# A change to a kernel

A Trainium2 kernel in raw Bass. Each change is traced through the code before it is run; then its result is given, and at the end why.

## The inputs

From the reference program:

~~~python
D_MODEL = 1024
BATCH = 1
SEQ = 1024
DEPTH = 2
N_EVEN = (DEPTH + 1) // 2
N_ODD = DEPTH // 2
HEAD_DIM = 64
ATTN_HEADS = D_MODEL // (2 * HEAD_DIM)
ATTN_KV_HEADS = max(1, ATTN_HEADS // 4)
WINDOW = 128
ATTN_BLOCK = 128
SSM_D_INNER = D_MODEL // 2
SSM_HEAD_DIM = 64
SSM_HEADS = SSM_D_INNER // SSM_HEAD_DIM
SSM_GROUPS = 2
SSM_D_STATE = 128
SSM_CONV = 4
SSM_CHUNK = 128
SSM_CONV_CH = SSM_D_INNER + 2 * SSM_GROUPS * SSM_D_STATE
Q_COLS = ATTN_HEADS * HEAD_DIM
KV_COLS = ATTN_KV_HEADS * HEAD_DIM
MIX_WIDTH = Q_COLS + SSM_D_INNER
IN_COLS = Q_COLS + 2 * KV_COLS + SSM_D_INNER + SSM_CONV_CH + SSM_HEADS
CONV_CH = D_MODEL
CONV_KERNEL = 31
MOE_GROUPS = 4
MOE_EXPERTS_PER_GROUP = 8
MOE_EXPERTS = MOE_GROUPS * MOE_EXPERTS_PER_GROUP
MOE_TOP_K = 2
EXPERT_FF = D_MODEL // 2
MOE_BLOCK = 128
RMS_EPS = 1e-6
LN_EPS = 1e-5
kernel_name = 'hybrid_swa_ssd_conformer_hmoe'
~~~

The reference program's inputs, by name, type and shape:

~~~text
x: float32 [1, 1024, 1024]
mix_norm_g: float32 [1, 1024]
w_in: float32 [1, 1024, 2312]
q_norm_g: float32 [1, 64]
k_norm_g: float32 [1, 64]
attn_sinks: float32 [1, 8]
ssm_conv_w: float32 [1, 4, 1024]
ssm_conv_b: float32 [1, 1024]
ssm_dt_bias: float32 [1, 8]
ssm_a_log: float32 [1, 8]
ssm_d: float32 [1, 8]
ssm_out_norm_g: float32 [1, 512]
w_out: float32 [1, 1024, 1024]
conv_norm_g: float32 [1, 1024]
conv_w_pw1: float32 [1, 1024, 2048]
conv_b_pw1: float32 [1, 2048]
conv_w_dw: float32 [1, 31, 1024]
conv_b_dw: float32 [1, 1024]
conv_ln_g: float32 [1, 1024]
conv_ln_b: float32 [1, 1024]
conv_w_pw2: float32 [1, 1024, 1024]
conv_b_pw2: float32 [1, 1024]
moe_norm_g: float32 [2, 1024]
moe_w_group: float32 [2, 1024, 4]
moe_b_group: float32 [2, 4]
moe_w_expert: float32 [2, 1024, 32]
moe_b_expert: float32 [2, 4, 8]
moe_w_gate_up: float32 [2, 32, 1024, 1024]
moe_w_down: float32 [2, 32, 512, 1024]
~~~

## The kernel

This version passes the check below. Parts that the changes do not touch are left out, as marked.

~~~python
from contextlib import ExitStack
import math
import numpy as np
import concourse.bass as bass
import concourse.mybir as mybir
from concourse.alu_op_type import AluOpType as ALU
F32 = mybir.dt.float32
I32 = mybir.dt.int32
BF16 = mybir.dt.bfloat16
ACT = mybir.ActivationFunctionType
AX = mybir.AxisListType
P = 128
D = 1024
T = 1024
NT = T // P
KD = D // P
DH = 64
# ... lines 18 to 26 left out
TAPS = 31
HALO = TAPS - 1
CT = D // P
NG, EG = 4, 8
# ... lines 31 to 33 left out
NR = NG + NE
# ... lines 35 to 43 left out
LOGITS_EARLY = (0, 3)
# ... lines 45 to 54 left out
    def __init__(self, eng, sem, per=None):
        self.eng, self.sem, self.per, self.base, self.n = eng, sem, per, 0, 0
# ... lines 57 to 59 left out
        self.base, self.n = turn * self.per, 0
# ... lines 61 to 95 left out
            self.ident = sb("ident", [P, P])
# ... lines 97 to 99 left out
            self.ps = ctx.enter_context(nc.psum_tensor("ps", [P, 8, 512], F32))
# ... lines 101 to 108 left out
            self.w_router = [sb("w_router", [P, KD, NR])] * 2
# ... lines 110 to 112 left out
            self.m_ss, self.m_rstd = sb("m_ss", [P, NT]), sb("m_rstd", [P, NT])
            self.early_gu = sb("early_gu", [P, CT * (HALO + T)])
            self.early_wd = sb("early_wd", [P, KF * D])
            self.c_rows = sb("c_rows", [P, D // 2])
# ... lines 117 to 130 left out
def load_router(k, sp, n):
    I = k.i
# ... lines 133 to 139 left out
def mixer(k):
    nc, x, ident, upper, ones, mhalf, ps = k.nc, k.x, k.ident, k.upper, k.ones, k.mhalf, k.ps
    I = k.i
    G_IN, CONV_B, CONV_W, G_SSM, G_QK, ROWS = 0, 1, 2, 6, 7, 8
    with ExitStack() as ctx:
        sb = lambda name, shape, dt=F32: ctx.enter_context(nc.sbuf_tensor(name, shape, dt))
        sem = semaphores(nc, ctx)
# ... lines 147 to 150 left out
        par = sb("m_par", [P, KD, ROWS])
# ... lines 152 to 157 left out
        rstd = sb("rstd", [P, NT])
        hn = sb("hn", [P, D])
        hT = hn[:, :].rearrange("p (k t) -> p k t", k=KD)
# ... lines 161 to 202 left out
        yT = sb("m_yT", [P, KD, P])
# ... lines 204 to 217 left out
        pv_out, y_out, yT_ready, x_added = sem("pv_out"), sem("y_out"), sem("yT_ready"), sem("x_added")
# ... lines 219 to 229 left out
        tile_squared, tile_rstd = sem("tile_squared"), sem("tile_rstd")
# ... lines 231 to 476 left out
        def _(dve):
            def normalise(c, p):
                dve.tensor_scalar(hn[:, :].unsqueeze(1), x[:, at(c), :], rstd[:, at(c)], None, ALU.mult).then_inc(hn_ready, 1)
            def hT_evacuate(c, p):
                dve.wait_ge(hn_turned, c + 1)
                for half in range(2):
                    dve.tensor_tensor(hT[:, 4 * half:4 * half + 4, :], ps[:, TR + half, :].rearrange("p (k t) -> p k t", k=4),
                                      par[:, 4 * half:4 * half + 4, G_IN:G_IN + 1].to_broadcast([P, 4, P]), ALU.mult).then_inc(hT_ready, 1)
# ... lines 485 to 495 left out
            def convolve(c, p, half):
                dve.wait_ge(x0_out if half == 0 else x1_out, c + 1)
                tiles = range(4 * half, 4 * half + 4)
                for j in range(SCONV):
                    for t in tiles:
                        src, w = cb[:, t, j:j + P], par[:, t, CONV_W + j:CONV_W + j + 1]
                        if j == 0:
                            ins = dve.tensor_scalar(cv[:, t, :], src, w, par[:, t, CONV_B:CONV_B + 1], ALU.mult, ALU.add)
                        else:
                            ins = dve.scalar_tensor_tensor(out=cv[:, t, :], in0=src, scalar=w, in1=cv[:, t, :], op0=ALU.mult, op1=ALU.add)
                        ins.then_inc(conv_done, 1)
                    if j < SCONV - 1:
                        dve.wait_ge(conv_done, 32 * c + 16 * half + 4 * (j + 1))
# ... lines 509 to 556 left out
            def add_to_x(c):
                for half, bank in enumerate(out_banks(c)):
                    dve.wait_ge(o_done, 2 * c + half + 1)
                    dve.tensor_tensor(x[:, at(c), 512 * half:512 * half + 512], ps[:, bank:bank + 1, :],
                                      x[:, at(c), 512 * half:512 * half + 512], ALU.add).then_inc(x_added, 1)
# ... lines 562 to 803 left out
def moe(k, layer):
    nc, x, ident, upper, ones, mhalf, ps, I = k.nc, k.x, k.ident, k.upper, k.ones, k.mhalf, k.ps, k.i
    PAD = 1 << 16
    EARLY = LOGITS_EARLY[layer]
    w_router, b_router, g_moe, gates = k.w_router[layer], k.b_router[layer], k.g_moe[layer], k.gates
# ... lines 809 to 814 left out
    with ExitStack() as ctx:
        sb = lambda name, shape, dt=F32: ctx.enter_context(nc.sbuf_tensor(f"{name}{layer}", shape, dt))
        sem = semaphores(nc, ctx, str(layer))
# ... lines 818 to 837 left out
        ss, rstd = k.m_ss, k.m_rstd
# ... lines 839 to 856 left out
        M = early([P, 2, NT, NE], 1)
# ... lines 858 to 909 left out
        zeroed = sem("zeroed")
# ... lines 911 to 926 left out
        GATE, UP, DOWN = 2, 3, 4
# ... lines 928 to 1117 left out
        def _(pe):
# ... lines 1119 to 1124 left out
            def route(i):
                pe.wait_ge(x_copied, 2 * (i - EARLY) + 2)
                for j in range(KD):
                    mm = pe.matmul(ps[:, LOGITS, i * NR:(i + 1) * NR], xT[:, i % 2, j, :], w_router[:, j, :], start=(j == 0), stop=(j == KD - 1))
                mm.then_inc(routed, 1)
# ... lines 1130 to 1222 left out
        def _(dve):
# ... lines 1224 to 1252 left out
            for j in range(2):
# ... lines 1254 to 1258 left out
                ins = tt(M[:, j, :, :].rearrange("p i (g e) -> p i g e", g=NG), go[:].unsqueeze(3).to_broadcast([P, NT, NG, EG]),
                         met[:].unsqueeze(2).to_broadcast([P, NT, NG, EG]), ALU.mult)
                if j == 0:
                    ins.then_inc(dve_link, 1)
# ... lines 1263 to 1268 left out
            tt(ex[:], top[1][:], top[0][:], ALU.subtract).then_inc(ex_in, 1)
# ... lines 1270 to 1276 left out
            dve.wait_ge(dve_link, link.base + link.n)
# ... lines 1278 to 1281 left out
            for j in range(2):
                tt(R[:, NT * j:NT * j + NT, :], pos_row[:, :].unsqueeze(1).to_broadcast([P, NT, P]),
                   rank_sel[:, NT * j:NT * j + NT].unsqueeze(2).to_broadcast([P, NT, P]), ALU.is_equal).then_inc(rows_ready, 1)
# ... lines 1285 to 1298 left out
            for half in range(2):
                dve.tensor_copy(tabT_rows[:].rearrange("p b (g h t) -> p h b g t", h=2, t=TB // 2)[:, half, :, :, :],
                                ps[:, TABLE, half * P // 2:(half + 1) * P // 2].rearrange("p (b t) -> p b t", t=TB // 2).unsqueeze(2)
                                .to_broadcast([P, P // TB, 4, TB // 2])).then_inc(tab_ready, 1)
# ... lines 1303 to 1311 left out
            link(tt(cmp[:], eid[:, :].unsqueeze(2).to_broadcast([P, NE, NE]), place[:, :].unsqueeze(1).to_broadcast([P, NE, NE]), ALU.is_equal))
            dve.wait_ge(spread, 2)
            row_index(ps[:, TOTALS, FIXED:NE], FIXED, NE)
            link(tt(cmp[:], cmp[:], eid[:, :].unsqueeze(1).to_broadcast([P, NE, NE]), ALU.mult))
# ... lines 1316 to 1320 left out
            def xT_evacuate(p, tokens, out):
                for half in range(2):
                    tt(xT[:, p, 4 * half:4 * half + 4, 0:tokens], ps[:, TRN + half, :].rearrange("p (k t) -> p k t", k=4)[:, :, 0:tokens],
                       g_exp[:, 4 * half:4 * half + 4].unsqueeze(2).to_broadcast([P, 4, tokens]), ALU.mult).then_inc(out, 1)
# ... lines 1325 to 1344 left out
            def count_overflow():
# ... lines 1346 to 1352 left out
                link(tt(excess[:], counts, cap_e[:], ALU.subtract))
                link(ts(extra[:], excess[:], 0.0, None, ALU.is_gt))
                for j in range(1, T // P):
                    link(stt(out=extra[:], in0=excess[:], scalar=float(j * P), in1=extra[:], op0=ALU.is_gt, op1=ALU.add))
            def place_overflow():
                link(dve.tensor_tensor_scan(incl[:], one_row[:], extra[:], 0.0, ALU.mult, ALU.add))
                link(dve.tensor_copy(n_over[:], incl[:, NE - 1:NE]))
                link(tt(cmp[:], incl[:].unsqueeze(1).to_broadcast([P, MAX_OVER, NE]), eid[:].unsqueeze(2).to_broadcast([P, MAX_OVER, NE]), ALU.is_le))
# ... lines 1361 to 1363 left out
                link(tt(shift[:], incl[:], extra[:], ALU.subtract))
                link(stt(out=shift[:], in0=shift[:], scalar=float(P), in1=cap_e[:], op0=ALU.mult, op1=ALU.subtract))
# ... lines 1366 to 1389 left out
            def over(j):
                dve.wait_ge(o_idx, j * 16 + 16)
                ts(over_h[:], over_slot[:], float(T), float(-T), ALU.is_ge, ALU.mult).then_inc(o_index, 1)
# ... lines 1393 to 1406 left out
C_GAIN, C_BA, C_BG, C_BDW, C_LNG, C_LNB, C_ROWS = TAPS, TAPS + 1, TAPS + 2, TAPS + 3, TAPS + 4, TAPS + 5, TAPS + 6
def load_conformer_rows(k, sp):
    I = k.i
    for at0, name, n in ((0, "conv_w_dw", TAPS), (C_GAIN, "conv_norm_g", 1), (C_BA, "conv_b_pw1", 2),
                         (C_BDW, "conv_b_dw", 1), (C_LNG, "conv_ln_g", 1), (C_LNB, "conv_ln_b", 1)):
        src = I[name][0] if n == TAPS else I[name].rearrange("a (n d) -> (a n) d", d=D)
        for half in range(2):
# ... lines 1414 to 1482 stand in the diff
        def _(sp):
# ... lines 1484 to 1504 stand in the diff
            def turn_x(i):
                pe.wait_ge(scale_ready, i + 1)
                if i >= 2:
                    pe.wait_ge(hT_low, i - 1)
                    pe.wait_ge(hT_high, 4 * (i - 1))
                for j in range(KD):
# ... lines 1511 to 1544 stand in the diff
                    mm = pe.transpose(ps[:, TURN1 + j // 4, (j % 4) * P:(j % 4 + 1) * P], conv[:, j, i * P:(i + 1) * P], ident[:])
                mm.then_inc(turned1, 1)
            def turn_back(i):
# ... lines 1548 to 1570 stand in the diff
            pe.wait_ge(hT_low, HT)
            pe.wait_ge(hT_high, 4 * HT)
            project_gate(0)
# ... lines 1574 to 1637 stand in the diff
            def square(i):
                act.wait_ge(x_sum, 2 * i + 2)
                if i:
                    act.wait_ge(squared, i)
                act.activation(junk, x[:, i, :], ACT.Square, accum_out=ss[:, i:i + 1]).then_inc(squared, 1)
            def spread(i):
# ... lines 1644 to 1677 stand in the diff
                    act.wait_ge(turned2, i - 1)
                un = un_of(i)
                for half in range(2):
                    act.activation(un[:, 2 * half:2 * half + 2, :], ps[:, TURN1 + half, :].rearrange("p (a t) -> p a t", a=2), ACT.Identity,
                                   bias=nb[:, i:i + 1], scale=rs[:, i:i + 1]).then_inc(un_ready, 1)
            def silu(i):
                act.wait_ge(turned2, i + 1)
                if i >= 2:
                    act.wait_ge(pw2_done, 2 * i - 2)
                yT = yT_of(i)
# ... lines 1688 to 1737 stand in the diff
                pool.tensor_tensor(rstd[:, i:i + 1], ss[:, i:i + 1], mhalf[:, 0:1], ALU.pow).then_inc(rstd_ready, 1)
            pool.wait_ge(turned, NT)
            for i in range(NT):
                pool.dma_start(x[:, i, :], I["conv_b_pw2"][0, :].partition_broadcast(P), accum_op=ALU.add).then_inc(biased, 16)
            def layer_norm_row(i):
                pool.wait_ge(mv_ready, i + 1)
                link(pool.tensor_scalar(rs[:, i:i + 1], mv[:, i, 1:2], LN_EPS, None, ALU.add))
# ... lines 1745 to 1765 stand in the diff
            pool.tensor_tensor(k.m_rstd[:, 0:SQUARED_EARLY], k.m_ss[:, 0:SQUARED_EARLY], mhalf[:, 0:SQUARED_EARLY], ALU.pow).then_inc(tile_rstd, 1)
        @block.vector
        def _(dve):
            def combine(i):
                dve.wait_ge(y_loaded[i], 32)
                for j, rows_of in enumerate((y0, y1)):
                    if j:
                        dve.wait_ge(x_sum, 2 * i + 1)
                    dve.scalar_tensor_tensor(out=x[:, i, :], in0=rows_of[:, i, :], scalar=k.gates[:, j, i:i + 1], in1=x[:, i, :],
# ... lines 1775 to 1788 stand in the diff
                    dve.bn_stats(stats[:, i, half, :], ps[:, TURN1 + half, :]).then_inc(stats_ready, 1)
                dve.wait_ge(stats_ready, 2 * i + 2)
                dve.bn_aggr(mv[:, i, :], stats[:, i, :, :]).then_inc(mv_ready, 1)
# ... lines 1792 to 1854 stand in the diff
          "moe_norm_g", "moe_w_group", "moe_b_group", "moe_w_expert", "moe_b_expert", "moe_w_gate_up",
          "moe_w_down"]
def kernel(**inputs):
# ... lines 1858 to 1865 left out
    out = nc.dram_tensor("out", (1, T, D), F32, kind="ExternalOutput").ap()
# ... lines 1867 to 1869 left out
~~~

## The check

Each version is built for the chip and then run in the instruction-level simulator with its race detector on. The run must end, and the outputs must be finite and agree with the reference within bounds. A version can fail by a data race, a semaphore race, a deadlock, NaN or inf, wrong values, a read of memory that it has not written, or a refusal by the build. The simulator fills memory that was never written with NaN and refuses most reads of bytes that still belong to an earlier tile.

## Change 1, to the kernel above

~~~diff
--- before.py
+++ after.py
@@ -1414,69 +1414,81 @@
             sp.dma_start(k.c_rows[C_ROWS * half + at0:C_ROWS * half + at0 + n, :], src[:, D // 2 * half:D // 2 * half + D // 2]).then_inc(k.rows_loaded, 16)
 def conformer(k):
     nc, x, ident, mhalf, ps, I = k.nc, k.x, k.ident, k.mhalf, k.ps, k.i
-    PE_TAPS = (4, 2)
-    PE_TAPS_ADDED = (4, 1)
-    ADDED = 3
     HALF = T // 2
     HT = NT // 2
-    UNITS = 2 * CT
-    added_units = [unit for unit in range(UNITS) if unit % CT != CT - 1]
-    pe_taps = lambda unit: (PE_TAPS_ADDED if unit in added_units else PE_TAPS)[unit // CT]
-    added_taps = lambda unit: ADDED if unit in added_units else 0
-    dve_taps = lambda unit: TAPS - pe_taps(unit) - added_taps(unit)
-    added_before = lambda unit, p: sum(ADDED for n, u in enumerate(added_units) if n % 2 == p and u < unit)
-    steps_to = lambda unit: sum(dve_taps(n) + 1 for n in range(unit))
+    HS = 15
+    STREAM = T // 2
+    PAIRS = 16
+    SPLIT = (0, 1, CT - 1)
+    UNIT_AT = ([(0, 0), (1, 0)] + [(c, h) for c in range(2, CT - 1) for h in range(2)]
+               + [(CT - 1, 0), (CT - 1, 1), (0, 1), (1, 1)])
+    UNITS = len(UNIT_AT)
+    PIECES = ([(0, 0, STREAM // 2), (1, 0, STREAM // 2)] + [(c, 0, STREAM) for c in range(2, CT - 1)]
+              + [(CT - 1, 0, STREAM // 2), (CT - 1, STREAM // 2, STREAM), (0, STREAM // 2, STREAM), (1, STREAM // 2, STREAM)])
+    FIRST_HALF_PIECES = CT
+    NP = len(PIECES)
+    ADDED_OF = {n: 4 if PIECES[n][2] - PIECES[n][1] == STREAM else 3 for n in range(NP) if n not in (FIRST_HALF_PIECES - 1, NP - 1)}
+    ADDED = max(ADDED_OF.values())
+    added_taps = lambda n: ADDED_OF.get(n, 0)
+    added_pieces = sorted(ADDED_OF)
+    added_before = lambda n: sum(added_taps(m) for m in range(n))
+    units_for = lambda n: 1 + max(i for i, (c, h) in enumerate(UNIT_AT) if c == PIECES[n][0] and STREAM // 2 * h < PIECES[n][2])
+    steps = lambda n: 2 + PAIRS + 1 + (PAIRS - 1 - added_taps(n) - 1) + (PAIRS - added_taps(n) - 1)
+    steps_to = lambda n: sum(steps(m) for m in range(n))
+    visit_of = [sum(UNIT_AT[i][0] != UNIT_AT[i - 1][0] for i in range(1, n + 1)) for n in range(UNITS)]
+    VISITS = visit_of[-1] + 1
+    channels_of = [UNIT_AT[visit_of.index(v)][0] for v in range(VISITS)]
+    units_to = [max(n for n in range(UNITS) if visit_of[n] == v) + 1 for v in range(VISITS)]
     with ExitStack() as ctx:
         sb = lambda name, shape, dt=F32: ctx.enter_context(nc.sbuf_tensor(name, shape, dt))
         sem = semaphores(nc, ctx)
         w_pw2 = sb("w_pw2", [P, KD, D])
         conv = sb("conv", [P, CT, T])
         hT = sb("c_hT", [P, KD, T])
-        u = k.early_gu[:, :].rearrange("p (c t) -> p c t", c=CT)
+        u = k.early_gu[:, 0:2 * CT * (HS + STREAM)].rearrange("p (s c t) -> p s c t", s=2, c=CT)
         wa, wg = (k.early_wd[:, 2 * KD * P * n:2 * KD * P * (n + 1)].rearrange("p (a k n) -> p a k n", a=2, k=KD) for n in range(2))
         par = sb("par", [P, CT, C_ROWS])
+        gs = sb("gs", [P, CT, PAIRS])
         ss, rstd = sb("c_ss", [P, NT]), sb("c_rstd", [P, NT])
         sig = sb("sig", [P, 2, HALF])
-        diag = sb("diag", [P, 2, max(PE_TAPS), P])
-        prod = sb("prod", [P, 2, ADDED, HALF])
-        acc = sb("acc", [P, 2, HALF])
+        prod = sb("prod", [P, ADDED, T])
+        acc = sb("acc", [P, 2, STREAM])
+        dd = sb("dd", [P, 2, HS + STREAM])
         stats, mv = sb("stats", [P, NT, 2, 6]), sb("mv", [P, NT, 2])
         rs, nb = sb("rs", [P, NT]), sb("nb", [P, NT])
-        scale = prod[:, 0, 0, 0:2 * P].rearrange("p (a t) -> p a t", a=2)
+        scale = prod[:, 0, 0:2 * P].rearrange("p (a t) -> p a t", a=2)
         y0, y1 = conv, w_pw2
         y_rows = k.ybuf.rearrange("(j p n) d -> j p n d", j=2, n=NT)
         tile_squared, tile_rstd = sem("c_tile_squared"), sem("c_tile_rstd")
         un_of = lambda i: hT[:, 4 * (i % 2):4 * (i % 2) + 4, 256:512]
         yT_of = lambda i: hT[:, :, P * (i % 2):P * (i % 2) + P]
+        by_stream = lambda ap: ap.rearrange("p (s t) -> p s t", s=2)
+        in_turn = lambda ap: ap.rearrange("p (t s) -> p s t", s=2)
+        hT_tile = lambda j, i: by_stream(hT[:, j, HALF * (i // HT):HALF * (i // HT) + HALF])[:, :, P // 2 * (i % HT):P // 2 * (i % HT) + P // 2]
         rows_turned, par_ready, x_sum, squared, rstd_ready, scale_ready = (sem(n) for n in (
             "rows_turned", "par_ready", "c_x_sum", "c_squared", "c_rstd_ready", "c_scale_ready"))
         y_loaded = [sem(f"c_y_loaded{i}_") for i in range(NT)]
         turned, hT_low, hT_high, pool_link = sem("c_turned"), sem("hT_low"), sem("hT_high"), sem("c_pool_link")
         w_loaded = [sem("w_loaded0_"), sem("w_loaded1_")]
-        pw2_loaded, zeroed = sem("pw2_loaded"), sem("c_zeroed")
+        pw2_loaded, zeroed, gs_ready = sem("pw2_loaded"), sem("c_zeroed"), sem("gs_ready")
         gate_done, lin_done, sig_ready, gated = sem("gate_done"), sem("lin_done"), sem("sig_ready"), sem("gated")
-        tapped, diag_ready, pe_tapped, conv_ready = sem("tapped"), sem("diag_ready"), sem("pe_tapped"), sem("conv_ready")
-        prod_ready, added = sem("prod_ready"), [sem("added0_"), sem("added1_")]
+        tapped, conv_ready = sem("tapped"), sem("conv_ready")
+        prod_ready, added = sem("prod_ready"), sem("added")
         turned1, stats_ready, mv_ready, nb_ready = sem("turned1"), sem("stats_ready"), sem("mv_ready"), sem("nb_ready")
         un_ready, biased, turned2, yT_ready, pw2_done, x_added = (sem(n) for n in (
             "un_ready", "biased", "turned2", "c_yT_ready", "pw2_done", "c_x_added"))
         r_scaled, r_turned, r_copied, r_done, r_kept = sem("r_scaled"), sem("r_turned"), sem("r_copied"), sem("r_done"), sem("r_kept")
         EARLY = LOGITS_EARLY[1]
         w_router, g_moe = k.w_router[1], k.g_moe[1]
-        rT = [sig[:, :, :].rearrange("p a (k t) -> p (a k) t", t=P), diag[:, :, :, :].rearrange("p a n t -> p (a n) t"),
+        rT = [sig[:, :, :].rearrange("p a (k t) -> p (a k) t", t=P), prod[:, 0, :].rearrange("p (k t) -> p k t", t=P),
               acc[:, :, :].rearrange("p a (k t) -> p (a k) t", t=P)]
-        R_BANK = (0, 1, 2)
-        R_LOGITS = 3
         block = ctx.enter_context(nc.Block())
-        GATE, LIN, TAP, TURN1, TURN2 = 0, 1, 3, 4, 6
-        TURN_CONV_IN = {9: 0, 10: 1, 12: 2, 14: 3}
-        NORMALISE_IN = {9: 0, 11: 1, 13: 2, 15: 3}
-        TURN_BACK_IN = {10: 0, 12: 1, 14: 2}
-        PROJECT_BACK_IN = {10: (0, 0), 11: (0, 1), 12: (1, 0), 13: (1, 1), 14: (2, 0), 15: (2, 1)}
-        pw2_bank = lambda i: TURN2 if i < HT else 2 * (i % 2)
-        def load_w(sp, unit):
+        GATE, LIN, TURN1, TURN2 = 0, 1, 4, 6
+        BACK, R_TURN, R_LOGITS = 0, 2, 3
+        PARAM = 3
+        def load_w(sp, v):
             w = I["conv_w_pw1"].rearrange("a (k p) n -> p (a k) n", p=P)
-            c, p = unit % CT, unit % 2
+            c, p = channels_of[v], v % 2
             sp.dma_start(wg[:, p, :, :], w[:, :, D + c * P:D + c * P + P]).then_inc(w_loaded[p], 16)
             sp.dma_start(wa[:, p, :, :], w[:, :, c * P:c * P + P]).then_inc(w_loaded[p], 16)
         @block.sync
@@ -1484,21 +1496,20 @@
             for i in range(NT):
                 sp.dma_start(y0[:, i, :], y_rows[0, :, i, :]).then_inc(y_loaded[i], 16)
                 sp.dma_start(y1[:, i, :], y_rows[1, :, i, :]).then_inc(y_loaded[i], 16)
-                if i == 2:
+                if i == HT - 1:
                     load_w(sp, 0)
             load_w(sp, 1)
             sp.wait_ge(x_sum, 2 * NT)
             sp.dma_start(w_pw2[:, :, :], I["conv_w_pw2"].rearrange("a (k p) n -> p (a k) n", p=P)).then_inc(pw2_loaded, 16)
-            for unit in range(2, UNITS):
-                sp.wait_ge(lin_done, unit - 1)
-                load_w(sp, unit)
-                if unit == CT:
+            for v in range(2, VISITS):
+                sp.wait_ge(lin_done, units_to[v - 2])
+                load_w(sp, v)
+                if v == CT // 2:
                     load_router(k, sp, 1)
             sp.wait_ge(lin_done, UNITS)
             load_first_down(k, sp, 1)
-            sp.wait_ge(prod_ready, ADDED * len(added_units))
-            sp.wait_ge(pe_tapped, UNITS)
-            sp.wait_ge(conv_ready, UNITS)
+            sp.wait_ge(prod_ready, 2 * added_before(NP))
+            sp.wait_ge(conv_ready, 2 * NP)
             load_first_gate_up(k, sp, 1)
         @block.tensor
         def _(pe):
@@ -1511,34 +1522,25 @@
                     mm = pe.matmul(ps[:, TURN1 + 2 * (i % 2) + j // 4, (j % 4) * P:(j % 4 + 1) * P], x[:, i, j * P:(j + 1) * P], scale[:, i % 2, :],
                                    start=True, stop=True)
                 mm.then_inc(turned, 1)
-            def project_gate(unit):
-                tokens = slice(HALF * (unit // CT), HALF * (unit // CT) + HALF)
-                pe.wait_ge(w_loaded[unit % 2], 32 * (unit // 2 + 1))
-                if unit:
-                    pe.wait_ge(sig_ready, unit)
+            def project_gate(n):
+                h, p = UNIT_AT[n][1], visit_of[n] % 2
+                pe.wait_ge(w_loaded[p], 32 * (visit_of[n] // 2 + 1))
+                if n:
+                    pe.wait_ge(sig_ready, n)
                 for j in range(KD):
-                    mm = pe.matmul(ps[:, GATE, :], wg[:, unit % 2, j, :], hT[:, j, tokens], start=(j == 0), stop=(j == KD - 1))
+                    mm = pe.matmul(ps[:, GATE, :], wg[:, p, j, :], hT[:, j, HALF * h:HALF * h + HALF], start=(j == 0), stop=(j == KD - 1))
                 mm.then_inc(gate_done, 1)
-            def project_lin(unit):
-                tokens = slice(HALF * (unit // CT), HALF * (unit // CT) + HALF)
-                if unit >= 2:
-                    pe.wait_ge(gated, unit - 1)
+            def project_lin(n):
+                h, p = UNIT_AT[n][1], visit_of[n] % 2
+                if n >= 2:
+                    pe.wait_ge(gated, n - 1)
                 for j in range(KD):
-                    mm = pe.matmul(ps[:, LIN + unit % 2, :], wa[:, unit % 2, j, :], hT[:, j, tokens], start=(j == 0), stop=(j == KD - 1))
+                    mm = pe.matmul(ps[:, LIN + n % 2, :], wa[:, p, j, :], hT[:, j, HALF * h:HALF * h + HALF], start=(j == 0), stop=(j == KD - 1))
                 mm.then_inc(lin_done, 1)
-            def convolve(unit):
-                pe.wait_ge(gated, unit + 1)
-                pe.wait_ge(diag_ready, unit + 1)
-                if unit:
-                    pe.wait_ge(conv_ready, unit)
-                for n in range(pe_taps(unit)):
-                    j = dve_taps(unit) + n + HALF * (unit // CT)
-                    mm = pe.matmul(ps[:, TAP, :], diag[:, unit % 2, n, :], u[:, unit % CT, j:j + HALF], start=(n == 0), stop=(n == pe_taps(unit) - 1))
-                mm.then_inc(pe_tapped, 1)
             def turn_conv(i):
-                pe.wait_ge(conv_ready, CT * (i // HT + 1))
-                for p in range(2):
-                    pe.wait_ge(added[p], 16 * added_before(CT * (i // HT + 1), p))
+                pieces = FIRST_HALF_PIECES if i < HT else NP
+                pe.wait_ge(conv_ready, 2 * pieces)
+                pe.wait_ge(added, 16 * added_before(pieces))
                 if i:
                     pe.wait_ge(un_ready, 2 * i)
                 for j in range(CT):
@@ -1548,23 +1550,39 @@
                 pe.wait_ge(un_ready, 2 * i + 2)
                 if i:
                     pe.wait_ge(yT_ready, CT * i)
-                if 0 < i <= HT:
-                    pe.wait_ge(x_added, 2 * i)
                 un = un_of(i)
                 for j in range(CT):
                     mm = pe.transpose(ps[:, TURN2 + j // 4, (j % 4) * P:(j % 4 + 1) * P], un[:, j // 2, (j % 2) * P:(j % 2 + 1) * P], ident[:])
                 mm.then_inc(turned2, 1)
             def project_back(i, half):
                 pe.wait_ge(yT_ready, CT * i + CT)
-                if i >= HT + 2:
-                    pe.wait_ge(x_added, 2 * i - 2)
+                if i:
+                    pe.wait_ge(x_added, 2 * i - 1 + half)
                 yT = yT_of(i)
                 for j in range(CT):
-                    mm = pe.matmul(ps[:, pw2_bank(i) + half, :], yT[:, j, :], w_pw2[:, j, 512 * half:512 * half + 512], start=(j == 0), stop=(j == CT - 1))
+                    mm = pe.matmul(ps[:, BACK + half, :], yT[:, j, :], w_pw2[:, j, 512 * half:512 * half + 512], start=(j == 0), stop=(j == CT - 1))
                 mm.then_inc(pw2_done, 1)
+            def turn_rows(t, half):
+                n = 2 * t + half
+                if n == 0:
+                    pe.wait_ge(gated, UNITS)
+                else:
+                    pe.wait_ge(r_copied, n)
+                if half == 0:
+                    pe.wait_ge(x_added, 2 * t + 2)
+                for j in range(4):
+                    mm = pe.transpose(ps[:, R_TURN, j * P:(j + 1) * P], x[:, t, (4 * half + j) * P:(4 * half + j + 1) * P], ident[:])
+                mm.then_inc(r_turned, 1)
+            def route(t):
+                if t == 0:
+                    pe.wait_ge(r_scaled, 1)
+                pe.wait_ge(r_copied, 2 * t + 2)
+                for j in range(KD):
+                    mm = pe.matmul(ps[:, R_LOGITS, t * NR:(t + 1) * NR], rT[t][:, j, :], w_router[:, j, :], start=(j == 0), stop=(j == KD - 1))
+                mm.then_inc(r_done, 1)
             pe.wait_ge(k.rows_loaded, 16 * 6 * 2)
             for j in range(CT // 2):
-                mm = pe.transpose(ps[:, TAP, j * 2 * C_ROWS:(j + 1) * 2 * C_ROWS], k.c_rows[0:2 * C_ROWS, j * P:(j + 1) * P], ident[0:2 * C_ROWS, 0:2 * C_ROWS])
+                mm = pe.transpose(ps[:, PARAM, j * 2 * C_ROWS:(j + 1) * 2 * C_ROWS], k.c_rows[0:2 * C_ROWS, j * P:(j + 1) * P], ident[0:2 * C_ROWS, 0:2 * C_ROWS])
             mm.then_inc(rows_turned, 1)
             for i in range(HT + 1):
                 turn_x(i)
@@ -1574,64 +1592,38 @@
             project_lin(0)
             for i in range(HT + 1, NT):
                 turn_x(i)
-            for unit in range(1, UNITS):
-                if unit == CT:
+            for n in range(1, UNITS):
+                if n == UNIT_AT.index((2, 1)):
                     pe.wait_ge(hT_low, NT)
                     pe.wait_ge(hT_high, 4 * NT)
-                project_gate(unit)
-                project_lin(unit)
-                if unit in TURN_BACK_IN:
-                    turn_back(TURN_BACK_IN[unit])
-                convolve(unit - 1)
-                if unit in PROJECT_BACK_IN:
-                    pe.wait_ge(pw2_loaded, 16)
-                    project_back(*PROJECT_BACK_IN[unit])
-                if unit in TURN_CONV_IN:
-                    turn_conv(TURN_CONV_IN[unit])
-            def turn_rows(i):
-                for half in range(2):
-                    n = 2 * i + half
-                    if n >= 3:
-                        pe.wait_ge(r_copied, n - 2)
-                    for j in range(4):
-                        mm = pe.transpose(ps[:, R_BANK[n % 3], j * P:(j + 1) * P], x[:, i, (4 * half + j) * P:(4 * half + j + 1) * P], ident[:])
-                    mm.then_inc(r_turned, 1)
-            def route(i):
-                pe.wait_ge(r_copied, 2 * i + 2)
-                for j in range(KD):
-                    mm = pe.matmul(ps[:, R_LOGITS, i * NR:(i + 1) * NR], rT[i][:, j, :], w_router[:, j, :], start=(j == 0), stop=(j == KD - 1))
-                mm.then_inc(r_done, 1)
-            turn_back(3)
-            convolve(UNITS - 1)
-            project_back(3, 0)
-            project_back(3, 1)
-            pe.wait_ge(x_added, 2 * EARLY)
+                project_gate(n)
+                project_lin(n)
+            turn_conv(0)
+            turn_back(0)
+            pe.wait_ge(pw2_loaded, 16)
             pe.wait_ge(sig_ready, UNITS)
-            turn_rows(0)
-            turn_rows(1)
-            turn_conv(HT)
-            pe.wait_ge(r_scaled, 1)
-            route(0)
-            route(1)
-            turn_rows(2)
-            turn_back(HT)
-            for i in range(HT, NT):
-                if i + 1 < NT:
+            pe.wait_ge(gated, UNITS - 1)
+            for i in range(NT):
+                if i + 1 < NT and i + 1 != HT:
                     turn_conv(i + 1)
-                if i == HT:
-                    route(2)
-                    pe.wait_ge(r_copied, 2 * EARLY)
-                if i == HT + 1:
-                    pe.wait_ge(r_kept, 1)
                 project_back(i, 0)
-                if i + 1 < NT:
+                if 1 <= i <= EARLY:
+                    turn_rows(i - 1, 0)
+                if 2 <= i <= EARLY + 1:
+                    route(i - 2)
+                if i + 1 < NT and i + 1 != HT:
                     turn_back(i + 1)
                 project_back(i, 1)
+                if 1 <= i <= EARLY:
+                    turn_rows(i - 1, 1)
+                if i + 1 == HT:
+                    turn_conv(HT)
+                    turn_back(HT)
         @block.scalar
         def _(act):
             junk = sig[:, :, :].rearrange("p a t -> p (a t)")
             act.wait_ge(rows_turned, 1)
-            turned_rows = ps[:, TAP, 0:CT * C_ROWS].rearrange("p (j h n) -> p h j n", h=2, n=C_ROWS)
+            turned_rows = ps[:, PARAM, 0:CT * C_ROWS].rearrange("p (j h n) -> p h j n", h=2, n=C_ROWS)
             for half in range(2):
                 act.activation(par[:, CT // 2 * half:CT // 2 * half + CT // 2, :], turned_rows[:, half, :, :], ACT.Copy).then_inc(par_ready, 1)
             act.wait_ge(par_ready, 2)
@@ -1644,34 +1636,28 @@
                 act.wait_ge(rstd_ready, i + 1)
                 if i >= 2:
                     act.wait_ge(turned, i - 1)
-                act.activation(scale[:, i % 2, :], ident[:], ACT.Copy, scale=rstd[:, i:i + 1]).then_inc(scale_ready, 1)
+                act.activation(by_stream(scale[:, i % 2, :]), in_turn(ident[:]), ACT.Copy, scale=rstd[:, i:i + 1]).then_inc(scale_ready, 1)
             def hT_evacuate(i):
                 act.wait_ge(turned, i + 1)
                 for j in range(4, KD):
-                    act.activation(hT[:, j, i * P:(i + 1) * P], ps[:, TURN1 + 2 * (i % 2) + 1, (j - 4) * P:(j - 3) * P], ACT.Copy,
+                    act.activation(hT_tile(j, i), by_stream(ps[:, TURN1 + 2 * (i % 2) + 1, (j - 4) * P:(j - 3) * P]), ACT.Copy,
                                    scale=par[:, j, C_GAIN:C_GAIN + 1]).then_inc(hT_high, 1)
-            def spread_taps(unit):
-                if unit >= 2:
-                    act.wait_ge(pe_tapped, unit - 1)
-                for n in range(pe_taps(unit)):
-                    j = dve_taps(unit) + n
-                    ins = act.activation(diag[:, unit % 2, n, :], ident[:], ACT.Copy, scale=par[:, unit % CT, j:j + 1])
-                ins.then_inc(diag_ready, 1)
-            def products(unit):
-                p = added_units.index(unit) % 2
-                act.wait_ge(gated, unit + 1)
-                if added_before(unit, p):
-                    act.wait_ge(added[p], 16 * added_before(unit, p))
-                at0 = HALF * (unit // CT)
-                for n in range(ADDED):
-                    j = TAPS - ADDED + n
-                    act.activation(prod[:, p, n, :], u[:, unit % CT, j + at0:j + at0 + HALF], ACT.Copy,
-                                   scale=par[:, unit % CT, j:j + 1]).then_inc(prod_ready, 1)
-            def sigmoid(unit):
-                act.wait_ge(gate_done, unit + 1)
-                if unit >= 2:
-                    act.wait_ge(gated, unit - 1)
-                act.activation(sig[:, unit % 2, :], ps[:, GATE, :], ACT.Sigmoid, bias=par[:, unit % CT, C_BG:C_BG + 1]).then_inc(sig_ready, 1)
+            def products(n):
+                c, k0, k1 = PIECES[n]
+                act.wait_ge(tapped, steps_to(n) + 2)
+                if added_before(n):
+                    act.wait_ge(added, 16 * added_before(n))
+                for m in range(added_taps(n)):
+                    q = PAIRS - 1 - m
+                    for s in range(2):
+                        act.activation(in_turn(prod[:, m, 0:2 * (k1 - k0)])[:, s, :], dd[:, s, q + k0:q + k1], ACT.Copy,
+                                       scale=par[:, c, 2 * q - 1 + s:2 * q + s]).then_inc(prod_ready, 1)
+            def sigmoid(n):
+                act.wait_ge(gate_done, n + 1)
+                if n >= 2:
+                    act.wait_ge(gated, n - 1)
+                c = UNIT_AT[n][0]
+                act.activation(sig[:, n % 2, :], ps[:, GATE, :], ACT.Sigmoid, bias=par[:, c, C_BG:C_BG + 1]).then_inc(sig_ready, 1)
             def normalise(i):
                 act.wait_ge(nb_ready, i + 1)
                 if i >= 2:
@@ -1688,50 +1674,42 @@
                 for j in range(CT):
                     act.activation(yT[:, j, :], ps[:, TURN2 + j // 4, (j % 4) * P:(j % 4 + 1) * P], ACT.Silu,
                                    bias=par[:, j, C_LNB:C_LNB + 1], scale=par[:, j, C_LNG:C_LNG + 1]).then_inc(yT_ready, 1)
+            PRODUCTS_BEHIND = {1: (0,), 3: (1,), 5: (2,), 7: (3,), 9: (4,), 11: (5,), 13: (6,)}
             for i in range(NT):
                 square(i)
                 if i >= 1:
                     spread(i - 1)
                 if i >= 2:
                     hT_evacuate(i - 2)
-                if i == HT + 2:
-                    spread_taps(0)
             spread(NT - 1)
             act.wait_ge(squared, NT)
             sigmoid(0)
             hT_evacuate(NT - 2)
             hT_evacuate(NT - 1)
-            for unit in range(1, UNITS):
-                spread_taps(unit)
-                sigmoid(unit)
-                if unit - 1 in added_units:
-                    products(unit - 1)
-                if unit in TURN_BACK_IN:
-                    silu(TURN_BACK_IN[unit])
-                if unit in NORMALISE_IN:
-                    normalise(NORMALISE_IN[unit])
-            silu(3)
-            act.wait_ge(gated, UNITS)
-            act.wait_ge(pe_tapped, UNITS)
-            for n in range(4):
-                act.wait_ge(r_turned, n + 1)
-                act.activation(rT[n // 2][:, 4 * (n % 2):4 * (n % 2) + 4, :].rearrange("p k t -> p (k t)"), ps[:, R_BANK[n % 3], :], ACT.Copy).then_inc(r_copied, 1)
-            SQUARES_BEHIND = {HT: (0, 1), HT + 1: (2, 3), HT + 2: (4,), HT + 3: (5,)}
-            for p in range(2):
-                act.wait_ge(added[p], 16 * added_before(UNITS, p))
-            for i in range(HT, NT):
+            for n in range(1, UNITS):
+                sigmoid(n)
+                for piece in PRODUCTS_BEHIND.get(n, ()):
+                    products(piece)
+            normalise(0)
+            silu(0)
+            products(FIRST_HALF_PIECES)
+            normalise(1)
+            silu(1)
+            products(FIRST_HALF_PIECES + 1)
+            act.wait_ge(added, 16 * added_before(NP))
+            for i in range(2, NT):
                 normalise(i)
                 silu(i)
-                for t in SQUARES_BEHIND[i]:
-                    act.wait_ge(x_added, 2 * t + 2)
-                    if t:
-                        act.wait_ge(tile_squared, t)
-                    act.activation(prod[:, 1, 0:2, :].rearrange("p a t -> p (a t)"), x[:, t, :], ACT.Square,
-                                   accum_out=k.m_ss[:, t:t + 1]).then_inc(tile_squared, 1)
+                act.wait_ge(x_added, 2 * (i - 2) + 2)
+                if i > 2:
+                    act.wait_ge(tile_squared, i - 2)
+                act.activation(prod[:, 1, :], x[:, i - 2, :], ACT.Square,
+                               accum_out=k.m_ss[:, i - 2:i - 1]).then_inc(tile_squared, 1)
         @block.gpsimd
         def _(pool):
             link = Link(pool, pool_link)
-            pool.memset(u[:, :, 0:HALO], 0.0).then_inc(zeroed, 1)
+            pool.memset(u[:, :, :, 0:HS], 0.0).then_inc(zeroed, 1)
+            pool.memset(dd[:, :, 0:HS], 0.0).then_inc(zeroed, 1)
             for i in range(NT):
                 pool.wait_ge(squared, i + 1)
                 link(pool.tensor_scalar(ss[:, i:i + 1], ss[:, i:i + 1], 1.0 / D, RMS_EPS, ALU.mult, ALU.add))
@@ -1745,21 +1723,21 @@
                 link(pool.tensor_tensor(rs[:, i:i + 1], rs[:, i:i + 1], mhalf[:, 0:1], ALU.pow))
                 link(pool.tensor_tensor(nb[:, i:i + 1], mv[:, i, 0:1], rs[:, i:i + 1], ALU.mult))
                 pool.tensor_scalar(nb[:, i:i + 1], nb[:, i:i + 1], -1.0, None, ALU.mult).then_inc(nb_ready, 1)
-            ROWS_AT = {(8, 0): 0, (9, 2): 1, (11, 2): 2, (13, 2): 3}
-            for k_, unit in enumerate(added_units):
-                c, p, at0 = unit % CT, k_ % 2, HALF * (unit // CT)
-                for n in range(ADDED):
-                    if (unit, n) in ROWS_AT:
-                        layer_norm_row(ROWS_AT[unit, n])
-                    if n == 0:
-                        pool.wait_ge(prod_ready, ADDED * (k_ + 1))
-                        pool.wait_ge(conv_ready, unit + 1)
+            ROWS_AT = {(FIRST_HALF_PIECES, 0): 0, (FIRST_HALF_PIECES, 2): 1, (FIRST_HALF_PIECES + 1, 0): 2}
+            for n in added_pieces:
+                c, k0, k1 = PIECES[n]
+                for m in range(added_taps(n)):
+                    if (n, m) in ROWS_AT:
+                        layer_norm_row(ROWS_AT[n, m])
+                    if m == 0:
+                        pool.wait_ge(prod_ready, 2 * added_before(n + 1))
+                        pool.wait_ge(conv_ready, 2 * n + 2)
                     else:
-                        pool.wait_ge(added[p], 16 * (added_before(unit, p) + n))
-                    pool.dma_start(conv[:, c, at0:at0 + HALF], prod[:, p, n, :], accum_op=ALU.add).then_inc(added[p], 16)
+                        pool.wait_ge(added, 16 * (added_before(n) + m))
+                    pool.dma_start(conv[:, c, 2 * k0:2 * k1], prod[:, m, 0:2 * (k1 - k0)], accum_op=ALU.add).then_inc(added, 16)
             pool.wait_ge(k.router_loaded, 16 * 6 * 2)
             pool.tensor_tensor(w_router[:, :, :], w_router[:, :, :], g_moe[:, :].unsqueeze(2).to_broadcast([P, KD, NR]), ALU.mult).then_inc(r_scaled, 1)
-            for i in range(HT, NT):
+            for i in range(len(ROWS_AT), NT):
                 layer_norm_row(i)
             pool.wait_ge(tile_squared, SQUARED_EARLY)
             link(pool.tensor_scalar(k.m_ss[:, 0:SQUARED_EARLY], k.m_ss[:, 0:SQUARED_EARLY], 1.0 / D, RMS_EPS, ALU.mult, ALU.add))
@@ -1775,14 +1753,16 @@
                                              op0=ALU.mult, op1=ALU.add).then_inc(x_sum, 1)
             def hT_evacuate(i):
                 dve.wait_ge(turned, i + 1)
-                dve.tensor_tensor(hT[:, 0:4, i * P:(i + 1) * P], ps[:, TURN1 + 2 * (i % 2), :].rearrange("p (k t) -> p k t", k=4),
-                                  par[:, 0:4, C_GAIN:C_GAIN + 1].to_broadcast([P, 4, P]), ALU.mult).then_inc(hT_low, 1)
-            def gate(unit):
-                at0 = HALO + HALF * (unit // CT)
-                dve.wait_ge(lin_done, unit + 1)
-                dve.wait_ge(sig_ready, unit + 1)
-                dve.scalar_tensor_tensor(out=u[:, unit % CT, at0:at0 + HALF], in0=ps[:, LIN + unit % 2, :], scalar=par[:, unit % CT, C_BA:C_BA + 1],
-                                         in1=sig[:, unit % 2, :], op0=ALU.add, op1=ALU.mult).then_inc(gated, 1)
+                dve.tensor_tensor(hT[:, 0:4, HALF * (i // HT):HALF * (i // HT) + HALF].rearrange("p j (s t) -> p j s t", s=2)[:, :, :, P // 2 * (i % HT):P // 2 * (i % HT) + P // 2],
+                                  ps[:, TURN1 + 2 * (i % 2), :].rearrange("p (j s t) -> p j s t", j=4, s=2),
+                                  par[:, 0:4, C_GAIN:C_GAIN + 1].unsqueeze(3).to_broadcast([P, 4, 2, P // 2]), ALU.mult).then_inc(hT_low, 1)
+            def gate(n):
+                c, h = UNIT_AT[n]
+                at0 = HS + STREAM // 2 * h
+                dve.wait_ge(lin_done, n + 1)
+                dve.wait_ge(sig_ready, n + 1)
+                dve.scalar_tensor_tensor(out=u[:, :, c, at0:at0 + STREAM // 2], in0=by_stream(ps[:, LIN + n % 2, :]), scalar=par[:, c, C_BA:C_BA + 1],
+                                         in1=by_stream(sig[:, n % 2, :]), op0=ALU.add, op1=ALU.mult).then_inc(gated, 1)
             def statistics(i):
                 dve.wait_ge(turned1, i + 1)
                 for half in range(2):
@@ -1792,63 +1772,98 @@
             def add_to_x(i, half):
                 dve.wait_ge(biased, 16 * NT)
                 dve.wait_ge(pw2_done, 2 * i + half + 1)
-                dve.tensor_tensor(x[:, i, 512 * half:512 * half + 512], ps[:, pw2_bank(i) + half, :],
+                dve.tensor_tensor(x[:, i, 512 * half:512 * half + 512], ps[:, BACK + half, :],
                                   x[:, i, 512 * half:512 * half + 512], ALU.add).then_inc(x_added, 1)
-            STATS_AT = {(8, 12): 0, (10, 6): 1, (12, 6): 2, (14, 6): 3}
-            ADD_AT = {(10, 9): (0, 0), (10, 24): (0, 1), (12, 9): (1, 0), (12, 24): (1, 1), (14, 9): (2, 0), (14, 24): (2, 1),
-                      (15, 18): (3, 0), (15, 28): (3, 1)}
-            def convolve(unit):
-                c, at0 = unit % CT, HALF * (unit // CT)
-                dve.wait_ge(gated, unit + 1)
-                if unit:
-                    dve.wait_ge(conv_ready, unit)
-                for j in range(dve_taps(unit)):
-                    src, w = u[:, c, j + at0:j + at0 + HALF], par[:, c, j:j + 1]
-                    if j >= 2:
-                        dve.wait_ge(tapped, steps_to(unit) + j - 1)
-                        ins = dve.scalar_tensor_tensor(out=acc[:, j % 2, :], in0=src, scalar=w, in1=acc[:, j % 2, :], op0=ALU.mult, op1=ALU.add)
-                    elif j == 0:
-                        ins = dve.tensor_scalar(acc[:, 0, :], src, w, par[:, c, C_BDW:C_BDW + 1], ALU.mult, ALU.add)
+            def keep_rows(t, half):
+                n = 2 * t + half
+                dve.wait_ge(r_turned, n + 1)
+                dve.tensor_copy(rT[t][:, 4 * half:4 * half + 4, :].rearrange("p k t -> p (k t)"), ps[:, R_TURN, :]).then_inc(r_copied, 1)
+            GATE_AT = {(1, 30): 2, (2, 12): 4, (2, 34): 5, (3, 12): 6, (3, 34): 7, (4, 12): 8, (4, 34): 9, (5, 12): 10, (5, 34): 11,
+                       (6, 12): 12, (6, 34): 13, (7, 20): 14, (8, 8): 15}
+            STATS_AT = {(8, 4): 0, (8, 38): 1, (9, 40): 2, (10, 36): 3}
+            KEEP_AT = {(10, 14): (0, 0), (10, 33): (0, 1)}
+            ADD_AT = {(9, 16): (0, 0), (9, 34): (0, 1), (10, 8): (1, 0), (10, 28): (1, 1)}
+            def between(n, step):
+                if (n, step) in GATE_AT:
+                    gate(GATE_AT[n, step])
+                if (n, step) in STATS_AT:
+                    statistics(STATS_AT[n, step])
+                if (n, step) in ADD_AT:
+                    add_to_x(*ADD_AT[n, step])
+                if (n, step) in KEEP_AT:
+                    keep_rows(*KEEP_AT[n, step])
+            def convolve(n):
+                c, k0, k1 = PIECES[n]
+                base, width = steps_to(n), k1 - k0
+                even, odd = u[:, 0, c, :], u[:, 1, c, :]
+                sums, out = [acc[:, p, 0:width] for p in range(2)], [in_turn(conv[:, c, 2 * k0:2 * k1])[:, s, :] for s in range(2)]
+                dve.wait_ge(gated, units_for(n))
+                if n:
+                    dve.wait_ge(conv_ready, 2 * n)
+                    dve.wait_ge(prod_ready, 2 * added_before(n))
+                low, high = max(HS, k0), HS + k1
+                dve.tensor_tensor(dd[:, 0, low:high], odd[:, low - 1:high - 1], even[:, low:high], ALU.subtract).then_inc(tapped, 1)
+                dve.tensor_tensor(dd[:, 1, low:high], odd[:, low:high], even[:, low:high], ALU.subtract).then_inc(tapped, 1)
+                for q in range(PAIRS):
+                    src, w = even[:, q + k0:q + k1], gs[:, c, q:q + 1]
+                    if q == 0:
+                        ins = dve.tensor_scalar(sums[0], src, w, par[:, c, C_BDW:C_BDW + 1], ALU.mult, ALU.add)
+                    elif q == 1:
+                        ins = dve.tensor_scalar(sums[1], src, w, None, ALU.mult)
                     else:
-                        ins = dve.tensor_scalar(acc[:, 1, :], src, w, None, ALU.mult)
+                        dve.wait_ge(tapped, base + 2 + q - 1)
+                        ins = dve.scalar_tensor_tensor(out=sums[q % 2], in0=src, scalar=w, in1=sums[q % 2], op0=ALU.mult, op1=ALU.add)
                     ins.then_inc(tapped, 1)
-                    if unit == 0 and j in (6, 12):
-                        hT_evacuate(NT - 2 + (j == 12))
-                    if j == 20 and unit + 1 < UNITS:
-                        gate(unit + 1)
-                    if (unit, j) in STATS_AT:
-                        statistics(STATS_AT[unit, j])
-                    if (unit, j) in ADD_AT:
-                        add_to_x(*ADD_AT[unit, j])
-                dve.wait_ge(tapped, steps_to(unit) + dve_taps(unit))
-                dve.tensor_tensor(acc[:, 0, :], acc[:, 0, :], acc[:, 1, :], ALU.add).then_inc(tapped, 1)
-                dve.wait_ge(pe_tapped, unit + 1)
-                dve.wait_ge(tapped, steps_to(unit + 1))
-                dve.tensor_tensor(conv[:, c, at0:at0 + HALF], ps[:, TAP, :], acc[:, 0, :], ALU.add).then_inc(conv_ready, 1)
+                    between(n, 2 + q)
+                dve.wait_ge(tapped, base + 2 + PAIRS)
+                dve.tensor_tensor(sums[0], sums[0], sums[1], ALU.add).then_inc(tapped, 1)
+                taps = [PAIRS - 1 - added_taps(n), PAIRS - added_taps(n)]
+                step = 2 + PAIRS + 1
+                for r in range(taps[1]):
+                    for s in range(2):
+                        if r < taps[s]:
+                            q = r + 1 - s
+                            dve.wait_ge(tapped, base + 2 + PAIRS + 1 + (2 * r + s - 1 - (r == taps[0]) if r else 0))
+                            ins = dve.scalar_tensor_tensor(out=out[s], in0=dd[:, s, q + k0:q + k1], scalar=par[:, c, 2 * q - 1 + s:2 * q + s],
+                                                           in1=out[s] if r else sums[0], op0=ALU.mult, op1=ALU.add)
+                            ins.then_inc(conv_ready if r == taps[s] - 1 else tapped, 1)
+                            step += 1
+                            between(n, step - 1)
             for i in range(NT):
                 combine(i)
                 if i == 1:
                     dve.wait_ge(par_ready, 2)
+                    pairs = par[:, :, 1:TAPS].rearrange("p c (q a) -> p c q a", a=2)
+                    dve.tensor_copy(gs[:, :, 0:1], par[:, :, 0:1]).then_inc(gs_ready, 1)
+                    dve.tensor_tensor(gs[:, :, 1:PAIRS], pairs[:, :, :, 0], pairs[:, :, :, 1], ALU.add).then_inc(gs_ready, 1)
                 if i >= 3:
                     hT_evacuate(i - 3)
             hT_evacuate(NT - 3)
-            dve.wait_ge(zeroed, 1)
+            dve.wait_ge(zeroed, 2)
+            dve.wait_ge(gs_ready, 2)
             gate(0)
-            for unit in range(UNITS):
-                convolve(unit)
-            statistics(HT)
-            for n in range(4, 2 * EARLY):
-                dve.wait_ge(r_turned, n + 1)
-                dve.wait_ge(r_copied, n)
-                dve.tensor_copy(rT[n // 2][:, 4 * (n % 2):4 * (n % 2) + 4, :].rearrange("p k t -> p (k t)"), ps[:, R_BANK[n % 3], :]).then_inc(r_copied, 1)
-            for i in range(HT, NT):
-                if i + 1 < NT:
+            hT_evacuate(NT - 2)
+            hT_evacuate(NT - 1)
+            convolve(0)
+            gate(1)
+            convolve(1)
+            gate(3)
+            for n in range(2, NP):
+                convolve(n)
+            for i in range(2, NT):
+                if i > 2 and i + 1 < NT and i + 1 != HT:
                     statistics(i + 1)
-                if i == HT:
+                add_to_x(i, 0)
+                if i <= EARLY:
+                    keep_rows(i - 1, 0)
+                add_to_x(i, 1)
+                if i <= EARLY:
+                    keep_rows(i - 1, 1)
+                if i + 1 == HT:
+                    statistics(HT)
+                if i == EARLY + 2:
                     dve.wait_ge(r_done, EARLY)
                     dve.tensor_copy(k.logits[:, 0:EARLY, :].rearrange("p i n -> p (i n)"), ps[:, R_LOGITS, 0:EARLY * NR]).then_inc(r_kept, 1)
-                for half in range(2):
-                    add_to_x(i, half)
 INPUTS = ["x", "mix_norm_g", "w_in", "q_norm_g", "k_norm_g", "attn_sinks", "ssm_conv_w", "ssm_conv_b",
           "ssm_dt_bias", "ssm_a_log", "ssm_d", "ssm_out_norm_g", "w_out", "conv_norm_g", "conv_w_pw1",
           "conv_b_pw1", "conv_w_dw", "conv_b_dw", "conv_ln_g", "conv_ln_b", "conv_w_pw2", "conv_b_pw2",
~~~

### Trace

1. Hunks in order.
 - Constants: PE taps give way to 11 pieces, 16 units, 10 visits.
 - Buffers: `u` re-viewed as [2,8,527]; `diag` goes; `gs`, `dd` come; `prod` becomes [4,1024]; `rT[1]` moves to `prod[:,0]`.
 - Semaphores: `gs_ready` new; `diag_ready`, `pe_tapped` go; `added` becomes one.
 - SP: weights loaded per visit.
 - PE: `convolve` goes; BACK in banks 0/1, R_TURN 2, R_LOGITS 3.
 - ACT: permuted `scale`, strided `hT_tile`, `products` from `dd`, new tail.
 - Pool: halo memsets, add DMAs per piece.
 - DVE: `gate`, `convolve`, `between`, tail.

2. Constants. PIECES 0,1 = (0,0,256),(1,0,256); 2..6 = channels 2..6 at (0,512); 7,8 = channel 7's halves; 9,10 = second halves of channels 0,1. ADDED is 3 for 0,1,8,9 and 4 for 2..6; 7 and 10 have none. `added_before(8)`=26, `added_before(11)`=32. `units_for` gives 1,2,4,6,8,10,12,13,14,15,16.

3. Is the filter the same? An output is the sum of w[j]·x[t-30+j]. For even output 2t, tap 2q meets even[t+q] and tap 2q-1 meets odd[t+q-1]. With dd0[i]=odd[i-1]-even[i] and gs[q]=w[2q-1]+w[2q], this is Σgs·even + Σw[2q-1]·dd0. For odd output, Σgs·even + Σw[2q]·dd1. Weight index `2 * q - 1 + s` fits both. With 4 added, DVE takes q=1..11 (s=0) and q=0..11 (s=1); ACT takes q=15..12 in both. Each term occurs once.

4. Bounds of `dd`. Piece 0 writes 15:271, reads 0:271; 0:15 is the pool's zero and `zeroed` ≥ 2 precedes. Piece 8 writes 256:527 and reads the same range; `odd[low-1]` is index 255, inside the first-half data 15:271. `u` takes 2·8·527=8432 elements, exactly `CT * (HALO + T)`.

5. Token order. `scale[p, 64s+t]` comes from ident[p,2t+s], so tile i lands stream-major; `hT_tile` puts it at 64·(i%4) in each stream of 256. `gate` writes `u[:, s, c, 15+256h:...]` from `by_stream`. `in_turn(conv...)` returns natural order, which `turn_conv` reads. Consistent.

6. `tapped` counts. Piece 1: two differences, 16 sums, one merge = 19, then taps [12,13]. r=1,s=0 waits base+20, which r=0,s=0 gives. At r=11, s=0 goes to `conv_ready`; s=1 makes 19+23=42. At r=12, s=1 waits 19+24-1=42, its predecessor. `steps`=2+16+1+11+12=42. Every in-place chain is waited on; the Trainium skill's Vector page warns that the DRAIN does not make a same-engine read after write safe.

7. Can `dd` or `prod` be overwritten while read? `convolve(n)` waits `prod_ready` ≥ 2·added_before(n), so ACT has finished earlier pieces. `products(n)` waits `added` ≥ 16·added_before(n), so all earlier DMAs have read `prod`. DMAs follow one another through `added`, and the first waits `conv_ready` ≥ 2n+2. No two accumulates overlap.

8. Aliases. `scale` lies in prod[:,0]; ACT waited `turned` ≥ 8 in `hT_evacuate(7)` before `products(0)`. `rT[1]`: `keep_rows(1,0)` needs r_turned 3, behind `turn_conv(3)` on PE, which needs un_ready 6, behind ACT's `added` ≥ 512. Square writes prod[:,1], apart from rT[1]. `rT[0]`=sig follows `gated` 16; `rT[2]`=acc follows piece 10. `un_of` writes hT only after `turn_conv(0)`, issued behind all projections.

9. PSUM. Bank 0: `sig_ready` 16. Bank 1 last holds unit 14, closed by `gated` 15. Bank 2 holds unit 15, and `turn_rows(0,0)` waits `gated` 16. Then BACK half by half: `project_back(i,half)` waits `x_added` ≥ 2i-1+half, the same half's previous reader. R_TURN waits `r_copied` ≥ n. Bank 3 is read by DVE only after `r_done` 3. Sequential route groups in bank 3 finish before the next start, so clearing bits is harmless.

10. Deadlock, first trips. gate(0) needs sigmoid(0); evacuations 6,7 follow, while PE's turn_x(7) needs hT_low 6 and hT_high 24, both available. Piece 1 waits prod_ready 6 from `products(0)`, which needs tapped 2. Gate(2) at step 30 needs sigmoid(2), needing gated 1. Middle, piece 4: gate(8),(9) at 12 and 34; sigmoid(9) needs gated 8; `products(4)` follows; piece 5 waits for it. No cycle. The step keys lie in 2..17 or 19..43 (41 or 49), so all fire.

11. Deadlock, last trips. STATS (8,4) needs `turn_conv(0)`: conv_ready 16, added 416, and PE past lin(15), gated 14. Pool row 0 feeds normalise(0), silu(0), products(8). Row 1 precedes DMA (8,2) and needs stats(1) at (8,38); that needs `turn_conv(1)`, gated 15 from (7,20). Piece 9 at 34 needs project_back(0,1), behind turn_back(1), un_ready 4, row 1: available. (10,28) needs pw2_done 4, behind turn_back(2), normalise(2), `added` 512; row 2 comes from stats(2) at (9,40). Fine.

12. Tail. i=2: add(2,1) is behind route(0) (r_copied 2, r_scaled) and turn_back(3), whose row 3 uses stats(3) at (10,36). i=3: keep_rows(2,·) needs x_added 6, then turn_conv(4). i=4: route(2) needs r_copied 6. i=5: logits. Squares cover tiles 0..5 as before. All satisfiable.

13. Weights. Visit v loads slot v%2 after `lin_done` ≥ units_to[v-2] (visit 2: 1; visit 8: 12). `w_loaded` thresholds 32·(v//2+1) match. Gate-up reload follows `conv_ready` 22, which comes behind the last reader of `u`.

14. Space: diag −4096, prod +4096, dd +4216, gs +512, so +4728 bytes. Printed buffers after: x, conv, w_pw2, hT 131072; early_gu 33728; early_wd at least 16384; c_rows 2048; par 1184; ident 512; sig 4096; acc 4096; prod 16384; dd 4216; gs 512: 214232. That exceeds 212992 (208 KiB). Yet the passing code already holds 209504 here plus router 1152, stats and small rows 640, and hidden upper (512 if P wide), gates and biases: at least about 212000, itself close to 212992. The declarations and the reserve are left out, so the real limit cannot be fixed; this stays an open risk.

15. Operands. The 4-D evacuation has three free dims, as in `M`'s write. Writes to PSUM come only from PE; GpSimd touches SBUF only. `gs_ready` 2 precedes the first read of gs.

16. Weighing: data flow, counts and banks close. The riskiest new access is the single-buffered `dd`, closed by `dve.wait_ge(prod_ready, 2 * added_before(n))`. The remaining doubt is SBUF space, which would be a build refusal. The forecast is a pass.

Verdict before the run: it passes the check (chance of passing: 72 in 100).

### Result

The version passed the check. It also gave the right result on a Trainium2 chip.

## Why change 1 passed

A near version deadlocked:

~~~text
DeadlockException: Deadlock detected!
simulate(): machine quiescent with 37 timeline(s) still parked — deadlock:
  core 0 I-10705: parked on SemWait { wait: SyncWait { sync_type: semaphore, id: 170, ant_name: Some("conv_ready"), wait_mode: sem_ge_imm, wait_value: Some(22), wait_reg: None }, receive_overhead_ns: 0 }
  core 0 I-11211: parked on SemWait { wait: SyncWait { sync_type: semaphore, id: 155, ant_name: Some("r_copied"), wait_mode: sem_ge_imm, wait_value: Some(1), wait_reg: None }, receive_overhead_ns: 29 }
[cut]
~~~

From that version to this one:

~~~diff
--- before.py
+++ after.py
@@ -1782,4 +1782,5 @@
                        (6, 12): 12, (6, 34): 13, (7, 20): 14, (8, 8): 15}
             STATS_AT = {(8, 4): 0, (8, 38): 1, (9, 40): 2, (10, 36): 3}
+            KEEP_AT = {(10, 14): (0, 0), (10, 33): (0, 1)}
             ADD_AT = {(9, 16): (0, 0), (9, 34): (0, 1), (10, 8): (1, 0), (10, 28): (1, 1)}
             def between(n, step):
@@ -1790,4 +1791,6 @@
                 if (n, step) in ADD_AT:
                     add_to_x(*ADD_AT[n, step])
+                if (n, step) in KEEP_AT:
+                    keep_rows(*KEEP_AT[n, step])
             def convolve(n):
                 c, k0, k1 = PIECES[n]
@@ -1848,6 +1851,4 @@
             for n in range(2, NP):
                 convolve(n)
-            keep_rows(0, 0)
-            keep_rows(0, 1)
             for i in range(2, NT):
                 if i > 2 and i + 1 < NT and i + 1 != HT:
~~~

The place that could most easily break is the circle between PE and DVE at the last piece. Inside `convolve(10)`, `STATS_AT` puts `statistics(3)` at step 36. It waits for `turned1` ≥ 4, which `turn_conv(3)` gives.

PE issues `turn_conv(3)` at i=2, after i=1's `turn_rows(0, 1)`. That call has n=1, so it runs `pe.wait_ge(r_copied, n)` with 1. Only `keep_rows(0, 0)` makes `r_copied` reach 1.

`KEEP_AT` puts that copy at (10, 14) and the second at (10, 33), both before step 36. The first needs `r_turned` 1 from `turn_rows(0, 0)`, which follows `project_back(1, 0)`. The second needs `turn_rows(0, 1)`, which follows `project_back(1, 1)`. All of this is available.

The near version called `keep_rows(0, 0)` after the whole loop of `convolve(n)`. DVE then waits at step 36, PE waits on `r_copied`, and the copy stands behind DVE's wait. I-11211, on `r_copied` 1, is likely `turn_rows(0, 1)`. I-10705, on `conv_ready` 22, is likely SP's `sp.wait_ge(conv_ready, 2 * NP)`, since piece 10 never ends.

The rule comes from the code: each engine's stream waits in program order, so the copy must precede the wait that depends on it.

The trace in hindsight. Steps 10 to 12 decided it, by walking PE, ACT, Pool and DVE through the first and middle pieces, pieces 8 to 10 and the tail. The recount gives the same 32 added taps, 42 `tapped` steps, `added` 416 and 512, and 214232 bytes.

There is a gap. Step 12 names `stats(3)` at (10,36) but does not ask what it needs, and no step sets (10, 14) against that wait. Step 16 names `dd` as the riskiest access instead.

Step 14's space doubt rested on left-out declarations. The build and the chip run settle it. Its printed buffers, with router and small rows, come to 216024 bytes, above the SBUF page's approximate 208 KiB.

To carry over. When copies that free a PSUM bank are interleaved into another engine's long loop, list every wait later in that loop, and check that the producer's queue can reach its signal without a copy placed after that wait.
